# A change to a kernel

A Trainium2 kernel in raw Bass. Each change is traced through the code before it is run; then its result is given, and at the end why.

## The inputs

From the reference program:

~~~python
D_MODEL = 1024
BATCH = 1
SEQ = 256
DEPTH = 2
PLE_DIM = 256
N_NORMS = 6
EPS = 1e-6
D_RNN = 1024
N_RNN_BLOCKS = 16
RNN_BLOCK = D_RNN // N_RNN_BLOCKS
CONV_WIDTH = 4
LRU_C = 8.0
N_DIFF_HEADS = 8
DIFF_HEAD_DIM = 64
DIFF_V_DIM = 2 * DIFF_HEAD_DIM
D_QK = N_DIFF_HEADS * 2 * DIFF_HEAD_DIM
D_ATTN = N_DIFF_HEADS * DIFF_V_DIM
ROPE_THETA = 10000.0
Q_BLOCK = 128
D_FF = 3584
N_EXPERTS = 8
TOP_K = 2
N_DENSE_LAYERS = (DEPTH + 1) // 2
N_MOE_LAYERS = DEPTH // 2
D_IN = 2 * D_RNN + 2 * D_QK + D_ATTN + 2 * D_MODEL
SPLIT_POINTS = (D_RNN, 2 * D_RNN, 2 * D_RNN + D_QK, 2 * D_RNN + 2 * D_QK,
                2 * D_RNN + 2 * D_QK + D_ATTN, 2 * D_RNN + 2 * D_QK + D_ATTN + D_MODEL)
kernel_name = 'hybrid_rglru_diffattn_moe_block'
~~~

The reference program's inputs, by name, type and shape:

~~~text
x: float32 [1, 256, 1024]
p: float32 [2, 1, 256, 256]
positions: int32 [1, 256]
norm_g: float32 [2, 6, 1024]
w_in: float32 [2, 1024, 7168]
conv_w: float32 [2, 4, 1024]
conv_b: float32 [2, 1024]
lru_wa: float32 [2, 16, 64, 64]
lru_ba: float32 [2, 1024]
lru_wx: float32 [2, 16, 64, 64]
lru_bx: float32 [2, 1024]
lru_lam: float32 [2, 1024]
diff_lambda: float32 [2, 4, 64]
subln_g: float32 [2, 128]
w_proj_a: float32 [2, 1024, 1024]
w_proj_b: float32 [2, 1024, 1024]
w_out: float32 [2, 1024, 1024]
ffn_w_gate: float32 [1, 1024, 3584]
ffn_w_up: float32 [1, 1024, 3584]
ffn_w_down: float32 [1, 3584, 1024]
router_w: float32 [1, 1024, 8]
moe_w_gate: float32 [1, 8, 1024, 3584]
moe_w_up: float32 [1, 8, 1024, 3584]
moe_w_down: float32 [1, 8, 3584, 1024]
ple_w_proj: float32 [2, 256, 1024]
ple_w_gate: float32 [2, 1024, 1024]
~~~

## The kernel

This version passes the check below. Parts that the changes do not touch are left out, as marked.

~~~python
import math
from contextlib import ExitStack
import numpy as np
import concourse.bass as bass
from concourse import mybir
ALU = mybir.AluOpType
ACT = mybir.ActivationFunctionType
AX = mybir.AxisListType
F32 = mybir.dt.float32
F32R = mybir.dt.float32r
I32 = mybir.dt.int32
P = 128
D = 1024
SEQ = 256
DEPTH = 2
KT = D // P
# ... lines 17 to 20 left out
EPS = 1e-6
HEADS = 8
HD = 64
# ... lines 24 to 50 left out
def bass_hybrid_rglru_diffattn_moe(nc, x, p, positions, norm_g, w_in, conv_w, conv_b, lru_wa, lru_ba, lru_wx,
# ... lines 52 to 55 left out
    with ctx:
        base0 = 16512
        cursor = [base0]
        def at(name, off, shape, dt=F32):
            return nc.alloc_sbuf_tensor_at(name, shape, dt, offset=off)
        def keep(name, shape, dt=F32):
            off = cursor[0]
            size = 4 * int(np.prod(shape[1:]))
            cursor[0] = off + (size + 31) // 32 * 32
            return at(name, off, shape, dt)
        raw = [keep(f"raw{i}", [P, CH]) for i in range(RAW)]
        whi = [keep(f"whi{i}", [P, CH], F32R) for i in range(SPL)]
        wlo = [keep(f"wlo{i}", [P, CH], F32R) for i in range(SPL)]
        XF = keep("XF", [P, KT, SEQ])
        PF = keep("PF", [P, DEPTH, PKT, SEQ])
        IDENT = keep("IDENT", [P, P])
        SWAP = keep("SWAP", [P, P])
        ONES = keep("ONES", [P, P])
        BEFORE = keep("BEFORE", [P, P])
        IOTA = keep("IOTA", [P, P])
        MASK = keep("MASK", [P, SEQ])
        COS = keep("COS", [P, SEQ])
        SIN = keep("SIN", [P, SEQ])
        V1 = keep("V1", [P, 98])
        V2 = keep("V2", [P, P])
        SPLAM = keep("SPLAM", [P, DEPTH * KT])
        GSUB = keep("GSUB", [P, DEPTH])
        NLAM = keep("NLAM", [P, DEPTH])
        EPSC = keep("EPSC", [P, 1])
        RW = keep("RW", [P, KT, EXPERTS])
        STD = keep("STD", [P, SEQ])
        RINV = keep("RINV", [P, SEQ])
        RCOL = keep("RCOL", [P, BLK])
        JUNK = keep("JUNK", [P, 1])
        SM = keep("SM", [P, 160])
        RT = keep("RT", [P, 18, BLK, EXPERTS])
        AMX = keep("AMX", [P, 2, 4])
        ASUM = keep("ASUM", [P, 2, 4])
        AR = keep("AR", [P, 2, 4])
        JR = keep("JR", [P, BLK, MAX_JOBS + 1])
        JC = keep("JC", [P, BLK, MAX_JOBS + 1])
        JINFO = keep("JINFO", [P, 4], I32)
        arena = cursor[0]
        KB = 1024
        end = 229344
        a0 = arena
        HH = at("HH", a0, [P, KT, SEQ], F32R)
        HL = at("HL", a0 + 8 * KB, [P, KT, SEQ], F32R)
        o_rin = a0 + 16 * KB
        RIN = at("RIN", o_rin, [P, KT, SEQ + 3])
        o_bd = o_rin + 8 * KB + 128
        BD = at("BD", o_bd, [P, 2, KT, P])
        YAH = at("YAH", o_rin, [P, KT, SEQ], F32R)
        YAL = at("YAL", o_bd, [P, KT, SEQ], F32R)
# ... lines 110 to 128 stand in the diff
        QS = at("QS", o_sga + 4 * KB, [P, 2, SEQ])
        COSR = at("COSR", o_sga + 6 * KB, [P, SEQ])
        SINR = at("SINR", o_sga + 7 * KB, [P, SEQ])
        top = o_sga + 8 * KB
        assert top <= end, (top, end)
        OALL, MSALL = Q, K
        YBH, YBL = HH, HL
        Z, ZSQ, HF = Q, K, at("HF", o_q + 16 * KB, [P, KT, SEQ])
        FH = at("FH", a0 + 16 * KB, [P, FT, SEQ], F32R)
        FL = at("FL", a0 + 44 * KB, [P, FT, SEQ], F32R)
        FS = at("FS", a0 + 72 * KB, [P, 2, 512])
        FA = at("FA", a0 + 76 * KB, [P, 2, 512])
        PP = (at("PP0", o_rt, [P, KT, SEQ]), at("PP1", o_q + 16 * KB, [P, KT, SEQ]))
        PG = at("PG", o_rt + 8 * KB, [P, 2, 512])
        PHI = at("PHI", o_rt + 12 * KB, [P, PKT, SEQ], F32R)
        PLO = at("PLO", o_rt + 14 * KB, [P, PKT, SEQ], F32R)
        HTH = at("HTH", a0, [P, BLK, D], F32R)
        HTL = at("HTL", a0 + 8 * KB, [P, BLK, D], F32R)
        XGH = at("XGH", a0 + 16 * KB, [P, KT, TOKENS], F32R)
        XGL = at("XGL", a0 + 20 * KB, [P, KT, TOKENS], F32R)
        ATH = at("ATH", a0 + 24 * KB, [P, FT, TOKENS], F32R)
        ATL = at("ATL", a0 + 38 * KB, [P, FT, TOKENS], F32R)
        o_m = a0 + 52 * KB
        FACC = at("FACC", o_q, [P, KT, SEQ])
        o_m = o_sga
        MS = at("MS", a0 + 52 * KB, [P, 2, 512])
        DSEL = at("DSEL", o_m, [P, BLK, TOKENS], F32R)
        DC = at("DC", o_m + 1 * KB, [P, BLK, TOKENS])
        S = at("S", o_m + 2 * KB, [P, SEQ])
        MA = at("MA", o_q + 8 * KB, [P, 2, 512])
        Y = at("Y", o_m + 4 * KB, [P, D])
        assert a0 + 56 * KB <= o_q
        XT = at("XT", o_q, [P, BLK, D])
        PT = at("PT", o_rt, [P, DEPTH * BLK, PLE])
        R1 = at("R1", o_rt + 4 * KB, [98, P])
        R2 = at("R2", o_rt + 5 * KB, [P, P])
        DL = at("DL", o_rt + 6 * KB, [P, DEPTH * 4, HD])
        POSI = at("POSI", o_gel, [P, SEQ], I32)
        POSF = at("POSF", o_gel + KB, [P, SEQ])
        TT = at("TT", o_gel + 2 * KB, [P, 4, SEQ])
        IFR = at("IFR", o_gel + 6 * KB, [P, 1])
        OT = at("OT", a0, [P, BLK, D])
        B = [ctx.enter_context(nc.psum_tensor(f"bank{i}", [P, 512], F32)) for i in range(8)]
        def sem(name):
            return ctx.enter_context(nc.semaphore(name))
        s_w = [sem(f"s_w{i}") for i in range(RAW)]
        s_hi = sem("s_hi")
        s_lo = sem("s_lo")
        s_pe = sem("s_pe")
        s_ld1 = sem("s_ld1")
        s_ld2 = sem("s_ld2")
        s_ldx = sem("s_ldx")
        s_bd = sem("s_bd")
        s_bdz = sem("s_bdz")
        s_pool = sem("s_pool")
        s_ac = sem("s_ac")
        s_dc = sem("s_dc")
        s_tp = sem("s_tp")
        s_tc = sem("s_tc")
        s_r0 = sem("s_r0")
        s_r1 = sem("s_r1")
        s_c0 = sem("s_c0")
        s_c1 = sem("s_c1")
        s_c2 = sem("s_c2")
        s_eva = sem("s_eva")
        s_evd = sem("s_evd")
        s_u = sem("s_u")
# ... lines 196 to 205 stand in the diff
        s_ge = sem("s_ge")
        s_tg = sem("s_tg")
        s_y = sem("s_y")
        s_yh = sem("s_yh")
        s_ya = sem("s_ya")
        s_qt = sem("s_qt")
        s_qs = sem("s_qs")
        s_qr = sem("s_qr")
        s_sc = sem("s_sc")
        s_mx = sem("s_mx")
        s_ex = sem("s_ex")
        s_df = sem("s_df")
        s_wt = sem("s_wt")
        s_wc = sem("s_wc")
# ... lines 220 to 225 stand in the diff
        s_ybh = sem("s_ybh")
        s_yb = sem("s_yb")
        s_m = sem("s_m")
        s_mh = sem("s_mh")
        s_ml = sem("s_ml")
        s_zq = sem("s_zq")
        s_zp = sem("s_zp")
        s_zm = sem("s_zm")
        s_zs = sem("s_zs")
        s_xn = sem("s_xn")
        s_xq = sem("s_xq")
        s_xm = sem("s_xm")
        s_xs = sem("s_xs")
        s_hf = sem("s_hf")
        s_hh = sem("s_hh")
        s_hl = sem("s_hl")
        f_g = sem("f_g")
        f_u = sem("f_u")
        f_s = sem("f_s")
        f_a = sem("f_a")
        f_h = sem("f_h")
        f_l = sem("f_l")
        s_ph = sem("s_ph")
        s_pl = sem("s_pl")
        s_pp = sem("s_pp")
        s_pr = sem("s_pr")
        s_pg = sem("s_pg")
        r_lg = sem("r_lg")
        r_d = sem("r_d")
        r_e = sem("r_e")
        r_sel = sem("r_sel")
        r_rk = sem("r_rk")
        r_j = sem("r_j")
        r_tp = sem("r_tp")
        r_th = sem("r_th")
        r_tl = sem("r_tl")
        m_z = sem("m_z")
        m_s = sem("m_s")
        m_a = sem("m_a")
        m_t = sem("m_t")
        m_th = sem("m_th")
        m_tl = sem("m_tl")
        m_d = sem("m_d")
        m_dc = sem("m_dc")
        m_p7 = sem("m_p7")
        m_b7 = sem("m_b7")
# ... lines 272 to 351 left out
        def _(pool):
# ... lines 353 to 357 left out
            pool.memset(EPSC[:, :], EPS).then_inc(s_pool, 1)
            pool.memset(RIN[:, :, 0:3], 0.0).then_inc(s_pool, 1)
# ... lines 360 to 385 left out
            pool.memset(RIN[:, :, 0:3], 0.0).then_inc(s_bdz, 1)
# ... lines 387 to 393 left out
        def _(act):
            chain = [0]
            def link(ins):
                chain[0] += 1
                ins.then_inc(s_ac, 1)
                act.wait_ge(s_ac, chain[0])
# ... lines 400 to 417 left out
            def hi(b, jobs=0):
                act.wait_ge(s_w[b % RAW], 16 * (b // RAW + 1) + 16 * (FFN // RAW) * jobs)
                for e in range(2):
# ... lines 421 to 423 left out
                    nc.scalar.activation(whi[b % SPL][:, r], raw[b % RAW][:, r], ACT.Copy).then_inc(s_hi, 1)
# ... lines 425 to 432 left out
            def gained(m):
                layer, n = m // 3, 2 * (m % 3)
                for i in range(4):
                    act.wait_ge(s_xn, 4 * m + i + 1)
                    for t in (2 * i, 2 * i + 1):
                        ins = nc.scalar.activation(HH[:, t, :], XF[:, t, :], ACT.Copy, scale=gcol(layer, n, t))
                    ins.then_inc(s_hh, 1)
            def root(m):
                act.wait_ge(s_xm, m + 1)
                nc.scalar.activation(STD[:, :], B[7][:, 0:SEQ], ACT.Sqrt, bias=EPSC[:, 0:1],
                                     scale=1.0 / D).then_inc(s_xs, 1)
            for n in range(4):
                act.wait_ge(s_tp, n + 1)
                nc.scalar.activation(XF[:, 2 * n:2 * n + 2, :], B[n][:, :].rearrange("p (t s) -> p t s", t=2),
                                     ACT.Copy).then_inc(s_xn, 1)
            act.wait_ge(s_tp, 5)
            nc.scalar.activation(V1[:, :], B[6][:, 0:98], ACT.Copy).then_inc(s_tc, 1)
            nc.scalar.activation(V2[:, :], B[6][:, 128:256], ACT.Copy).then_inc(s_tc, 1)
# ... lines 451 to 454 left out
            for b in range(1, SPL):
                hi(b)
            act.wait_ge(s_c0, 1)
            nc.scalar.activation(SM[:, 0:16], SM[:, 16:32], ACT.Exp).then_inc(s_c1, 1)
            nc.scalar.activation(SM[:, 64:68], SM[:, 68:72], ACT.Exp).then_inc(s_c1, 1)
            for n in range(2):
                act.wait_ge(s_tp, 6 + n)
                nc.scalar.activation(PF[:, n, :, :], B[4 + n][:, :].rearrange("p (t s) -> p t s", t=2),
                                     ACT.Copy).then_inc(s_tc, 1)
            act.wait_ge(s_r0, 1)
            nc.scalar.activation(SIN[:, :], TT[:, 0, :], ACT.Sin).then_inc(s_r1, 1)
            nc.scalar.activation(COS[:, :], TT[:, 1, :], ACT.Sin).then_inc(s_r1, 1)
            def sqrt_set():
                nc.scalar.activation(JUNK[:, :], EPSC[:, :], ACT.Sqrt)
            def postnorm(n):
                sqrt_set()
                act.wait_ge(s_zm, n + 1)
                nc.scalar.activation(STD[:, :], B[3][:, 0:SEQ], ACT.Sqrt, bias=EPSC[:, 0:1],
                                     scale=1.0 / D).then_inc(s_zs, 1)
            def pair(t, i):
                return t[:, 2 * i:2 * i + 2, :]
            def bank2(n):
                return B[n][:, :].rearrange("p (t s) -> p t s", t=2)
            def gate_functions(layer, j):
                for t in (2 * j, 2 * j + 1):
                    act.wait_ge(s_gt, KT * layer + t + 1)
                    bank = B[3 if t % 2 == 0 else 7]
                    col = layer * KT + t
                    link(nc.scalar.activation(T2[:, t, :], bank[:, 0:SEQ], ACT.Sigmoid, bias=V2[:, 80 + col:81 + col]))
                    nc.scalar.activation(IG[:, t, :], bank[:, SEQ:], ACT.Sigmoid, bias=V2[:, 96 + col:97 + col])
                    if layer == 0 and t == 0:
                        act.wait_ge(s_c2, 1)
                    ins = nc.scalar.activation(T2[:, t, :], T2[:, t, :], ACT.Tanh, scale=SPLAM[:, col:col + 1])
                    ins.then_inc(s_ga, 1)
            def mixer(layer):
                b = BASE[layer]
                for c in range(MIX):
                    hi(b + c + SPL)
                    if c == 0:
                        root(3 * layer)
                    if 4 <= c < 12:
                        i = c - 4
                        n = 8 * layer + i
                        if i >= 2:
                            act.wait_ge(s_qr, n - 1)
                        nc.scalar.activation(QT[:, i % 2, :, :], bank2(c % 3), ACT.Copy).then_inc(s_eva, 1)
# ... lines 501 to 507 stand in the diff
                                                       scale=RCOL[:, k:k + 1])
                        ins.then_inc(s_eva, 1)
                    elif c == 20:
                        act.wait_ge(s_evd, evd(layer, 19))
                        nc.scalar.activation(GEL[:, :, :], GEL[:, :, :], ACT.Gelu_apprx_tanh).then_inc(s_ge, 1)
                    elif c == 22:
                        act.wait_ge(s_y, layer + 1)
                        nc.scalar.activation(YAH[:, :, :], GEL[:, :, :], ACT.Copy).then_inc(s_yh, 1)
                    elif c >= 36:
                        i = c - 36
                        nc.scalar.activation(pair(Z, i), bank2(c % 3), ACT.Copy)
                        nc.scalar.activation(pair(ZSQ, i), bank2(c % 3), ACT.Square).then_inc(s_eva, 1)
                    if 2 <= c < 6:
# ... lines 521 to 532 stand in the diff
                        act.wait_ge(s_mx, n + 1)
                        sc, q = SC[:, h % 2, :], h % 2
                        for m in range(2):
                            nc.scalar.activation(sc[:, P * m:P * m + P], sc[:, P * m:P * m + P], ACT.Exp,
                                                 bias=AMX[:, q, m:m + 1], scale=HD ** -0.5,
                                                 accum_out=ASUM[:, q, m:m + 1])
                        for m in range(2):
                            r = sc[:, SEQ * (m + 1):SEQ * (m + 2)]
                            ins = nc.scalar.activation(r, r, ACT.Exp, bias=AMX[:, q, 2 + m:3 + m], scale=HD ** -0.5,
                                                       accum_out=ASUM[:, q, 2 + m:3 + m])
                        ins.then_inc(s_ex, 1)
                    if 21 <= c < 29:
                        i = c - 21
                        dst = pair(SGA, i) if i < 4 else pair(SGB, i - 4)
                        act.wait_ge(s_evd, evd(layer, c - 1))
                        nc.scalar.activation(dst, dst, ACT.Tanh, scale=0.5).then_inc(s_tg, 1)
                    h = c - 16
                    if 0 <= h < HEADS:
                        n = HEADS * layer + h
                        act.wait_ge(s_wt, n + 1)
                        if h >= 2:
                            act.wait_ge(s_o, n - 1)
                        nc.scalar.activation(WT[:, h % 2, :], B[6][:, 0:384], ACT.Copy).then_inc(s_wc, 1)
                    h = c - 17
                    if 0 <= h < HEADS:
                        n = HEADS * layer + h
                        act.wait_ge(s_o, n + 1)
                        if h >= 2:
                            act.wait_ge(s_om, n - 1)
                        nc.scalar.activation(OALL[:, h, :], B[7][:, 0:SEQ], ACT.Copy)
                        nc.scalar.activation(OSQ[:, h % 2, :], B[7][:, 0:SEQ], ACT.Square).then_inc(s_oc, 1)
                    h = c - 18
# ... lines 565 to 576 stand in the diff
                        nc.scalar.activation(YBH[:, 4 * g:4 * g + 4, :], OALL[:, 4 * g:4 * g + 4, :],
                                             ACT.Copy).then_inc(s_ybh, 1)
                    if 32 <= c < 36:
                        i = c - 32
                        act.wait_ge(s_m, 4 * layer + i + 1)
                        nc.scalar.activation(pair(YAH, i), pair(SGB, i), ACT.Copy, scale=0.5).then_inc(s_mh, 1)
            def split_p(layer):
                nc.scalar.activation(PHI[:, :, :], PF[:, layer, :, :], ACT.Copy).then_inc(s_ph, 1)
            def embed(b, layer, bank):
                hi(b + SPL)
                for n in range(4):
                    ins = nc.scalar.activation(pair(PP[layer], n), bank2(bank + n), ACT.Copy)
                ins.then_inc(s_pp, 1)
            def embed_gates(b, jobs, layer, z0):
                for i in range(4):
                    if i < 1 or not layer:
                        hi(b + i + SPL, jobs)
                    if i == 0:
                        root(3 * layer + 2)
                    act.wait_ge(s_pr, 4 * layer + i + 1)
                    nc.scalar.activation(PG[:, i % 2, :], PG[:, i % 2, :], ACT.Sigmoid).then_inc(s_pg, 1)
                    if i >= 1:
                        square_z(z0 + i, i - 1, Z)
                square_z(z0 + 4, 3, Z)
            def square_z(n, i, z):
                act.wait_ge(s_zp, n)
                nc.scalar.activation(pair(ZSQ, i), pair(z, i), ACT.Square).then_inc(s_zq, 1)
            mixer(0)
            postnorm(0)
            gained(1)
            squares(1)
            def dense(s, b, it):
                for n in range(2):
                    nb = b + n + SPL
                    act.wait_ge(s_w[nb % RAW], 16 * (nb // RAW + 1) + 32 * it)
                    for e in range(2):
                        act.wait_ge(s_pe, 2 * (b + n) + e + 1 + 24 * it)
                        r = slice(HC * e, HC * e + HC)
                        nc.scalar.activation(whi[nb % SPL][:, r], raw[nb % RAW][:, r], ACT.Copy).then_inc(s_hi, 1)
                    if n == 0 and isinstance(s, int) and s == 0:
                        root(1)
                q = (b - FFN0) // 2 % 2
                act.wait_ge(f_g, s + 3)
                nc.scalar.activation(FS[:, q, :], FS[:, q, :], ACT.Silu).then_inc(f_s, 1)
                act.wait_ge(f_a, s + 3)
                nc.scalar.activation(FH[:, bass.ds(2 * s, 2), :] if not isinstance(s, int) else pair(FH, s),
                                     FA[:, q, :].rearrange("p (t s) -> p t s", t=2), ACT.Copy).then_inc(f_h, 1)
            for s in range(2):
                dense(s, FFN0 + 2 * s, 0)
            with act.Fori(0, 2) as it:
                nc.scalar.activation(JUNK[:, :], EPSC[:, :], ACT.Silu)
# ... lines 628 to 647 left out
            for n in range(4):
                act.wait_ge(r_tp, n + 1)
                nc.scalar.activation(HTH[:, n // 2, 512 * (n % 2):512 * (n % 2) + 512], B[R_BANK[n]][:, :],
                                     ACT.Copy).then_inc(r_th, 1)
# ... lines 652 to 654 left out
            for u in range(2):
                act.wait_ge(m_p7, u + 1)
                nc.scalar.activation(XGH[:, 4 * u:4 * u + 4, :], B[7][:, :].rearrange("p (t s) -> p t s", t=4),
                                     ACT.Copy).then_inc(m_b7, 1)
            act.wait_ge(r_j, 1)
            jobs = act.value_load(JINFO[0:1, 0:1], min_val=EXPERTS, max_val=MAX_JOBS)
            with act.Fori(0, jobs) as j:
                nc.scalar.activation(JUNK[:, :], EPSC[:, :], ACT.Silu)
                for c in range(FFN):
# ... lines 664 to 668 left out
                    if c % 4 == 2 and 6 <= c <= 30:
                        f = (c - 6) // 4
                        act.wait_ge(m_t, 7 * j + f + 1)
                        nc.scalar.activation(ATH[:, 4 * f:4 * f + 4, :], B[6][:, :].rearrange("p (t s) -> p t s", t=4),
                                             ACT.Copy).then_inc(m_th, 1)
                    if c in GATHER[:2]:
                        u = GATHER.index(c)
                        act.wait_ge(m_p7, 4 + U7 * j + 5 + u + 1)
                        nc.scalar.activation(XGH[:, 4 * u:4 * u + 4, :],
                                             B[7][:, :].rearrange("p (t s) -> p t s", t=4), ACT.Copy).then_inc(m_b7, 1)
                nc.scalar.activation(Y[:, 0:512], B[4][:, :], ACT.Copy).then_inc(m_y0, 1)
# ... lines 680 to 686 left out
            for n in range(4):
                act.wait_ge(s_ot, n + 1)
                nc.scalar.activation(OT[:, n // 2, 512 * (n % 2):512 * (n % 2) + 512], B[n][:, :],
                                     ACT.Copy).then_inc(s_oo, 1)
        @block.vector
        def _(dve):
# ... lines 693 to 697 left out
            def link(ins):
                dve.wait_ge(s_dc, mark(ins))
# ... lines 700 to 718 left out
                    dve.wait_ge(s_tc, 2)
                for i in range(4):
                    dve.wait_ge(s_hh, 4 * (m if m < 4 else m - 1) + i + 1)
                    for t in (2 * i, 2 * i + 1):
                        ins = v.scalar_tensor_tensor(out=HL[:, t, :], in0=XF[:, t, :], scalar=gcol(layer, n, t),
                                                     in1=HH[:, t, :].bitcast(F32), op0=ALU.mult, op1=ALU.subtract)
                    ins.then_inc(s_hl, 1)
            def inverse(m):
                dve.wait_ge(s_xs, m + 1)
                link(v.reciprocal(RINV[:, :], STD[:, :]))
            def scaled(dst, src):
                return v.tensor_tensor(dst, src, RINV[:, :].unsqueeze(1).to_broadcast([P, 2, SEQ]), ALU.mult)
            def postnorm(n, z):
                layer, g = n // 3, 2 * (n % 3) + 1
                dve.wait_ge(s_zs, n + 1)
                link(v.reciprocal(RINV2[:, :], STD[:, :]))
                done = []
                def normal(i):
                    for t in (2 * i, 2 * i + 1):
                        ins = v.scalar_tensor_tensor(out=z[:, t, :], in0=z[:, t, :], scalar=gcol(layer, g, t),
                                                     in1=RINV2[:, :], op0=ALU.mult, op1=ALU.mult)
                    done.append(mark(ins))
                def add(i):
                    dve.wait_ge(s_dc, done[i])
                    v.tensor_tensor(pair(XF, i), pair(XF, i), pair(z, i), ALU.add).then_inc(s_xn, 1)
                normal(0)
                for i in range(1, 4):
                    normal(i)
                    add(i - 1)
                add(3)
            def convolve(layer, j):
                link(scaled(RIN[:, 2 * j:2 * j + 2, 3:], bank2(j % 3)))
                dve.sem_inc(s_evd, 1)
                if j == 0:
                    dve.wait_ge(s_bdz if layer else s_pool, 3 if layer else 15)
                for tap in range(4):
                    for t in (2 * j, 2 * j + 1):
                        w = V2[:, (layer * 4 + tap) * KT + t:(layer * 4 + tap) * KT + t + 1]
                        u = U[:, t, :]
                        r = RIN[:, t, tap:tap + SEQ]
                        if tap == 0:
                            col = 64 + layer * KT + t
                            ins = v.tensor_scalar(u, r, w, V2[:, col:col + 1], ALU.mult, ALU.add)
                        else:
                            ins = v.scalar_tensor_tensor(out=u, in0=r, scalar=w, in1=u, op0=ALU.mult, op1=ALU.add)
                    if tap < 3:
# ... lines 765 to 790 stand in the diff
                v.tensor_tensor(COSR[:, :], COS[:, :], RINV[:, :], ALU.mult)
                link(v.tensor_tensor(SINR[:, :], SIN[:, :], RINV[:, :], ALU.mult))
            def rotate(layer, i):
                n = 8 * layer + i
                dst = pair(Q, i) if i < 4 else pair(K, i - 4)
                cos, sin = (t[:, :].unsqueeze(1).to_broadcast([P, 2, SEQ]) for t in (COSR, SINR))
                dve.wait_ge(s_qs, n + 1)
                v.tensor_tensor(QS[:, :, :], bank2(6), sin, ALU.mult)
                link(v.tensor_tensor(dst, QT[:, i % 2, :, :], cos, ALU.mult))
                v.tensor_tensor(dst, dst, QS[:, :, :], ALU.add).then_inc(s_qr, 1)
            def mask_max(layer, h):
                n, q = HEADS * layer + h, h % 2
                dve.wait_ge(s_sc, n + 1)
                if h >= 2:
                    dve.wait_ge(s_wt, n - 1)
                for m in range(2):
                    v.tensor_tensor_reduce(SC[:, q, P * m:P * m + P], B[4 + m][:, 0:P], MASK[:, P:SEQ], 1.0,
                                           -3e38, ALU.add, ALU.max, AMX[:, q, m:m + 1])
                for m in range(2):
                    ins = v.tensor_tensor_reduce(SC[:, q, SEQ * (m + 1):SEQ * (m + 2)], B[4 + m][:, P:P + SEQ],
                                                 MASK[:, :], 1.0, -3e38, ALU.add, ALU.max, AMX[:, q, 2 + m:3 + m])
                link(ins)
                v.tensor_scalar(AMX[:, q, :], AMX[:, q, :], -HD ** -0.5, None, ALU.mult).then_inc(s_mx, 1)
            def difference(layer, h):
                n, q = HEADS * layer + h, h % 2
                dve.wait_ge(s_ex, n + 1)
                link(v.reciprocal(AR[:, q, :], ASUM[:, q, :]))
                odd = AR[:, q, :].rearrange("p (b m) -> p b m", m=2)[:, :, 1]
                v.tensor_scalar(odd, odd, NLAM[:, layer:layer + 1], None, ALU.mult)
                for b, r in ((0, SC[:, q, 0:P]), (1, SC[:, q, SEQ:2 * SEQ])):
                    ins = v.tensor_scalar(r, r, AR[:, q, 2 * b:2 * b + 1], None, ALU.mult)
                link(ins)
                v.scalar_tensor_tensor(out=SC[:, q, 0:P], in0=SC[:, q, P:2 * P], scalar=AR[:, q, 1:2],
                                       in1=SC[:, q, 0:P], op0=ALU.mult, op1=ALU.add)
                v.scalar_tensor_tensor(out=SC[:, q, SEQ:2 * SEQ], in0=SC[:, q, 2 * SEQ:3 * SEQ],
                                       scalar=AR[:, q, 3:4], in1=SC[:, q, SEQ:2 * SEQ], op0=ALU.mult,
                                       op1=ALU.add).then_inc(s_df, 1)
# ... lines 828 to 834 stand in the diff
                dve.wait_ge(s_ybh, 2 * layer + g + 1)
                r = lambda t: t[:, 4 * g:4 * g + 4, :]
                v.tensor_tensor(r(YBL), r(OALL), r(YBH).bitcast(F32), ALU.subtract).then_inc(s_yb, 1)
            def mixer(layer):
                b = BASE[layer]
                for c in range(MIX):
                    lo(b + c + SPL)
                    if c == 0:
                        inverse(3 * layer)
                        dve.sem_inc(s_ri, 1)
                    if c < 4:
                        convolve(layer, c)
                    if c == 4:
                        tables_scaled(layer)
                        dve.wait_ge(s_rt, layer + 1)
                        for k in range(BLK):
                            ins = v.tensor_copy(RCOL[:, k:k + 1], B[6][:, P * k:P * k + 1])
# ... lines 852 to 860 stand in the diff
                            dve.wait_ge(s_qr, 8 * layer + 8)
                        scaled(pair(SGA, c - 20), bank2(c % 3)).then_inc(s_evd, 1)
                    if 24 <= c < 28:
                        if c == 24:
                            dve.wait_ge(s_ya, layer + 1)
                        scaled(pair(SGB, c - 24), bank2(c % 3)).then_inc(s_evd, 1)
                    if c == 21:
# ... lines 868 to 873 stand in the diff
                    if 14 <= c < 22:
                        mask_max(layer, c - 14)
                    if 15 <= c < 23:
                        difference(layer, c - 15)
                    if 28 <= c < 32:
                        i = c - 28
                        if i == 0:
# ... lines 881 to 886 stand in the diff
                        split_heads(layer, c - 30)
                    if 32 <= c < 36:
                        i = c - 32
                        v.scalar_tensor_tensor(out=pair(SGB, i), in0=pair(SGB, i), scalar=1.0, in1=bank2(c % 3),
                                               op0=ALU.add, op1=ALU.mult).then_inc(s_evd, 1)
                        dve.wait_ge(s_evd, evd(layer, c))
                        v.tensor_tensor(pair(SGB, i), pair(SGB, i), pair(SGA, i), ALU.add).then_inc(s_m, 1)
                        dve.wait_ge(s_mh, 4 * layer + i + 1)
                        v.scalar_tensor_tensor(out=pair(YAL, i), in0=pair(SGB, i), scalar=0.5,
                                               in1=pair(YAH, i).bitcast(F32), op0=ALU.mult,
                                               op1=ALU.subtract).then_inc(s_ml, 1)
            def split_p(layer):
                dve.wait_ge(s_ph, layer + 1)
                v.tensor_tensor(PLO[:, :, :], PF[:, layer, :, :], PHI[:, :, :].bitcast(F32),
                                ALU.subtract).then_inc(s_pl, 1)
            def embed_gates(b, jobs, layer):
                for i in range(4):
                    if i < 1 or not layer:
                        lo(b + i + SPL, jobs)
                    else:
                        dve.wait_ge(s_pe, 2 * (b + i + 1) + 2 * FFN * jobs)
                    if i == 0:
                        inverse(3 * layer + 2)
                        dve.wait_ge(s_pp, layer + 1)
                    scaled(PG[:, i % 2, :].rearrange("p (t s) -> p t s", t=2), bank2(4 + i)).then_inc(s_pr, 1)
                    dve.wait_ge(s_pg, 4 * layer + i + 1)
                    v.tensor_tensor(pair(Z, i), PG[:, i % 2, :].rearrange("p (t s) -> p t s", t=2), pair(PP[layer], i),
                                    ALU.mult).then_inc(s_zp, 1)
            lo(0)
            gained(0)
            for b in range(1, SPL):
                lo(b)
            dve.wait_ge(s_ld2, 16 * N_LD2)
            link(v.tensor_copy(POSF[:, :], POSI[:, :]))
            link(v.tensor_scalar(TT[:, 0, :], POSF[:, :], IFR[:, 0:1], None, ALU.mult))
            magic = 1.5 * 2.0 ** 23
            link(v.tensor_scalar(TT[:, 1, :], TT[:, 0, :], 1.0 / (2 * math.pi), None, ALU.mult))
            link(v.tensor_scalar(TT[:, 1, :], TT[:, 1, :], magic, None, ALU.add))
            link(v.tensor_scalar(TT[:, 1, :], TT[:, 1, :], -magic, None, ALU.add))
            c1 = 6.28125
            c2 = math.floor((2 * math.pi - c1) * 2.0 ** 20) / 2.0 ** 20
            c3 = 2 * math.pi - c1 - c2
            for c in (c1, c2, c3):
                link(v.scalar_tensor_tensor(out=TT[:, 0, :], in0=TT[:, 1, :], scalar=-c, in1=TT[:, 0, :],
                                            op0=ALU.mult, op1=ALU.add))
            link(v.tensor_scalar(TT[:, 0, :], TT[:, 0, :], 3.1415925, -3.1415925, ALU.min, ALU.max))
            link(v.scalar_tensor_tensor(out=TT[:, 2, :], in0=TT[:, 0, :], scalar=-1.0, in1=TT[:, 0, :],
                                        op0=ALU.mult, op1=ALU.max))
            v.tensor_scalar(TT[:, 1, :], TT[:, 2, :], -1.0, math.pi / 2, ALU.mult, ALU.add).then_inc(s_r0, 1)
# ... lines 936 to 942 left out
            v.tensor_reduce(SM[:, 68:72], TT[:, 3, :].rearrange("p (a d) -> p a d", a=4), AX.X,
                            ALU.add).then_inc(s_c0, 1)
            dve.wait_ge(s_c1, 2)
            for layer in range(DEPTH):
# ... lines 947 to 949 left out
                v.tensor_scalar(NLAM[:, layer:layer + 1], NLAM[:, layer:layer + 1], -init, None, ALU.add)
                v.tensor_scalar(GSUB[:, layer:layer + 1], V1[:, 96 + layer:97 + layer], 1.0 - init, None, ALU.mult)
            y, s1, s2, poly = SM[:, 0:16], SM[:, 72:88], SM[:, 88:104], SM[:, 104:120]
            link(v.tensor_scalar(s1, y, 2.0, None, ALU.add))
            link(v.reciprocal(s1, s1))
# ... lines 955 to 957 left out
            for n in (15, 13, 11, 9, 7, 5, 3):
                link(v.scalar_tensor_tensor(out=poly, in0=poly, scalar=1.0 / n, in1=s2, op0=ALU.add, op1=ALU.mult))
            link(v.scalar_tensor_tensor(out=poly, in0=poly, scalar=1.0, in1=s1, op0=ALU.add, op1=ALU.mult))
            link(v.scalar_tensor_tensor(out=poly, in0=poly, scalar=2.0, in1=SM[:, 32:48], op0=ALU.mult, op1=ALU.add))
# ... lines 962 to 1009 left out
            link(v.reciprocal(RINV[:, :], STD[:, :]))
# ... lines 1011 to 1022 left out
            for b in range(BLK):
                v.tensor_scalar(desc[:, b, :], IOTA[:, 0:EXPERTS], -1.0, float(EXPERTS), ALU.mult, ALU.add)
# ... lines 1025 to 1027 left out
            for one, top in ((O1, M1), (O2, M2)):
# ... lines 1029 to 1033 left out
                link(v.scalar_tensor_tensor(out=rt(LG), in0=rt(one), scalar=-3e38, in1=rt(LG), op0=ALU.mult,
                                            op1=ALU.add))
            v.tensor_tensor(SM[:, 50:52].rearrange("p (b e) -> p b e", b=BLK), rt1(M2), rt1(M1),
                            ALU.subtract).then_inc(r_d, 1)
            v.tensor_tensor(rt(SEL), rt(O1), rt(O2), ALU.add).then_inc(r_sel, 1)
# ... lines 1039 to 1046 left out
            link(v.scalar_tensor_tensor(out=rt(RK), in0=B[0][:, 0:16].rearrange("p (b e) -> p b e", b=BLK),
                                        scalar=1.0, in1=rt(SEL), op0=ALU.add, op1=ALU.mult))
            link(v.tensor_scalar(JR[:, :, 0:EXPERTS], rt(RK), -1.0, None, ALU.add))
# ... lines 1050 to 1057 left out
            link(v.tensor_scalar(rt1(W1), ex, 1.0, None, ALU.add))
            link(v.reciprocal(rt1(W1), rt1(W1)))
# ... lines 1060 to 1062 left out
            link(v.tensor_tensor(rt(COMB), rt(COMB), rt(TMP), ALU.add))
# ... lines 1064 to 1067 left out
            link(v.tensor_tensor_scan(count, over, RT[:, TMP, 0, :], 0.0, ALU.add, ALU.add))
            link(v.tensor_scalar(SM[:, 140:141], count[:, EXPERTS - 1:EXPERTS], float(EXPERTS), None, ALU.add))
            for e in range(MAX_EXTRA):
# ... lines 1071 to 1073 left out
                link(v.tensor_tensor_reduce(junk, mt, IOTA[:, 0:EXPERTS], 1.0, 0.0, ALU.mult, ALU.add,
                                            SM[:, 141 + e:142 + e]))
                for b in range(BLK):
                    link(v.tensor_scalar(RT[:, W1, b, :], JR[:, b, 0:EXPERTS], -float(TOKENS), None, ALU.add))
                    link(v.tensor_tensor_reduce(junk, mt, RT[:, W1, b, :], 1.0, 0.0, ALU.mult, ALU.add,
                                                JR[:, b, EXPERTS + e:EXPERTS + e + 1]))
                    link(v.tensor_tensor_reduce(junk, mt, RT[:, COMB, b, :], 1.0, 0.0, ALU.mult, ALU.add,
# ... lines 1081 to 1089 left out
            with dve.Fori(0, jobs) as j:
                for c in range(FFN):
# ... lines 1092 to 1097 left out
                    if c in SCATTER:
# ... lines 1099 to 1102 left out
                        v.tensor_tensor(pair(FACC, i), pair(FACC, i), bank2(7), ALU.add).then_inc(m_b7, 1)
# ... lines 1104 to 1124 left out
            for i in range(4):
                dve.wait_ge(m_p7, 4 + U7 * jobs + i + 1)
                v.tensor_tensor(pair(FACC, i), pair(FACC, i), bank2(i), ALU.add).then_inc(s_zp, 1)
# ... lines 1128 to 1133 left out
        def _(pe):
# ... lines 1135 to 1203 left out
            def gate_products(layer, t):
# ... lines 1205 to 1209 left out
                if t >= 2:
                    pe.wait_ge(s_ga, n - 1)
                bank = B[3 if t % 2 == 0 else 7]
                for kind in range(2):
                    ins = mm(bank[:, SEQ * kind:SEQ * kind + SEQ], BD[:, kind, t, :], U[:, t, :],
# ... lines 1215 to 1224 left out
            def scores(layer, h):
                n = HEADS * layer + h
# ... lines 1227 to 1237 left out
            def turn(layer, h):
                n = HEADS * layer + h
# ... lines 1240 to 1242 left out
                sc = SC[:, h % 2, :]
                for i, c in enumerate((0, SEQ, SEQ + P)):
                    ins = nc.tensor.transpose(B[6][:, P * i:P * i + P], sc[:, c:c + P], IDENT[:, :])
                ins.then_inc(s_wt, 1)
            def values(layer, h):
                n = HEADS * layer + h
# ... lines 1249 to 1254 left out
                mm(B[7][:, 0:SEQ], V[:, 0, c], WT[:, h % 2, 0:SEQ], start=True, stop=False, skip_group_check=True)
                mm(B[7][:, P:SEQ], V[:, 1, c], WT[:, h % 2, SEQ:SEQ + P], start=False, stop=True,
                   skip_group_check=True).then_inc(s_o, 1)
            def head_square(layer, h):
                n = HEADS * layer + h
                pe.wait_ge(s_oc, n + 1)
                if h:
                    pe.wait_ge(s_oe, n)
                mm(B[3][:, 0:SEQ], ONES[:, :], OSQ[:, h % 2, :], start=True, stop=True).then_inc(s_om, 1)
            def mixer(layer):
                b = BASE[layer]
                for c in range(MIX):
# ... lines 1267 to 1274 left out
                    elif c < 28:
                        ready = lambda k: pe.wait_ge(s_hl, 12 * layer + k // 2 + 1) if k % 2 == 0 else None
                        chunk8(b + c, (HH, HL), bank, ready if c == 0 else None)
                    elif c < 32:
# ... lines 1279 to 1281 left out
                    elif c < 36:
# ... lines 1283 to 1491 left out
~~~

## The check

Each version is built for the chip and then run in the instruction-level simulator with its race detector on. The run must end, and the outputs must be finite and agree with the reference within bounds. A version can fail by a data race, a semaphore race, a deadlock, NaN or inf, wrong values, a read of memory that it has not written, or a refusal by the build. The simulator fills memory that was never written with NaN and refuses most reads of bytes that still belong to an earlier tile.

## Change 1, to the kernel above

~~~diff
--- before.py
+++ after.py
@@ -110,19 +110,19 @@
         o_rt = o_bd + 8 * KB
         T2 = at("T2", o_rt, [P, KT, SEQ])
         IG = at("IG", o_rt + 8 * KB, [P, KT, SEQ])
-        SC = at("SC", o_rt, [P, 2, 3 * SEQ])
-        WT = at("WT", o_rt + 6 * KB, [P, 2, 3 * P])
-        OSQ = at("OSQ", o_rt + 9 * KB, [P, 2, SEQ])
+        SC = at("SC", o_bd, [P, 2, 3 * SEQ])
+        WT = at("WT", o_rt, [P, 2, 3 * P])
+        OSQ = at("OSQ", o_rt + 8 * KB, [P, 2, SEQ])
         o_gel = o_rt + 16 * KB
         GEL = at("GEL", o_gel, [P, KT, SEQ])
         SGB = at("SGB", o_gel, [P, KT, SEQ])
         U = at("U", o_gel, [P, KT, SEQ])
+        SQ = at("SQ", o_gel, [P, KT, SEQ])
         RINV2 = at("RINV2", o_gel, [P, SEQ])
         o_q = o_gel + 8 * KB
         Q = at("Q", o_q, [P, KT, SEQ])
         K = at("K", o_q + 8 * KB, [P, KT, SEQ])
         V = at("V", o_q + 16 * KB, [P, BLK, D])
-        SQ = at("SQ", o_q + 16 * KB, [P, KT, SEQ])
         o_sga = o_q + 24 * KB
         SGA = at("SGA", o_sga, [P, KT, SEQ])
         QT = at("QT", o_sga, [P, 2, 2, SEQ])
@@ -196,10 +196,10 @@
         s_gt = sem("s_gt")
         s_ga = sem("s_ga")
         s_sq = sem("s_sq")
+        s_iu = sem("s_iu")
         s_den = sem("s_den")
-        s_sc2 = sem("s_sc2")
+        s_bl = sem("s_bl")
         s_al = sem("s_al")
-        s_bl = sem("s_bl")
         s_ri = sem("s_ri")
         s_rt = sem("s_rt")
         s_rc = sem("s_rc")
@@ -220,6 +220,7 @@
         s_o = sem("s_o")
         s_oc = sem("s_oc")
         s_om = sem("s_om")
+        s_or = sem("s_or")
         s_oe = sem("s_oe")
         s_os = sem("s_os")
         s_yf = sem("s_yf")
@@ -501,7 +502,6 @@
                     elif 12 <= c < 16:
                         if c == 12:
                             act.wait_ge(s_rc, layer + 1)
-                            act.wait_ge(s_bl, layer + 1)
                         for k in range(BLK):
                             ins = nc.scalar.activation(V[:, k, 256 * (c - 12):256 * (c - 11)],
                                                        B[c % 3][:, 256 * k:256 * k + 256], ACT.Copy,
@@ -521,12 +521,15 @@
                         gate_functions(layer, c - 2)
                     if c == 6:
                         act.wait_ge(s_ga, KT * (layer + 1))
+                        act.wait_ge(s_iu, layer + 1)
                         nc.scalar.activation(SQ[:, :, :], T2[:, :, :], ACT.Sqrt).then_inc(s_sq, 1)
                     if c == 7:
                         nc.scalar.activation(T2[:, :, :], T2[:, :, :], ACT.Copy, bias=1.0).then_inc(s_den, 1)
-                    if c == 10:
-                        act.wait_ge(s_sc2, layer + 1)
-                        nc.scalar.activation(T2[:, :, :], T2[:, :, :], ACT.Copy, bias=-1.0, scale=2.0).then_inc(s_al, 1)
+                    if c in (12, 16):
+                        g = (c - 12) // 4
+                        act.wait_ge(s_bl, KT * layer + 4 * g + 4)
+                        r = T2[:, 4 * g:4 * g + 4, :]
+                        nc.scalar.activation(r, r, ACT.Copy, bias=-1.0, scale=2.0).then_inc(s_al, 1)
                     h = c - 14
                     if 0 <= h < HEADS:
                         n = HEADS * layer + h
@@ -565,12 +568,13 @@
                     if 0 <= h < HEADS:
                         n = HEADS * layer + h
                         act.wait_ge(s_om, n + 1)
-                        nc.scalar.activation(MSALL[:, h, :], B[3][:, 0:SEQ], ACT.Copy).then_inc(s_oe, 1)
+                        nc.scalar.activation(MSALL[:, h, :], B[3][:, 0:SEQ], ACT.Copy, bias=EPS,
+                                             scale=1.0 / P).then_inc(s_oe, 1)
                     if c == 28:
-                        act.wait_ge(s_oe, HEADS * (layer + 1))
+                        act.wait_ge(s_or, HEADS * (layer + 1))
                         for g in range(2):
                             r = MSALL[:, 4 * g:4 * g + 4, :]
-                            nc.scalar.activation(r, r, ACT.Sqrt, bias=EPSC[:, 0:1], scale=1.0 / P).then_inc(s_os, 1)
+                            nc.scalar.activation(r, r, ACT.Sqrt).then_inc(s_os, 1)
                     if c in (29, 30):
                         g = c - 29
                         act.wait_ge(s_yf, 2 * layer + g + 1)
@@ -765,26 +769,24 @@
                         link(ins)
                     else:
                         ins.then_inc(s_u, 1)
-            def recurrence(layer, step):
-                if step == 0:
-                    dve.wait_ge(s_ga, KT * (layer + 1))
-                    v.tensor_tensor(IG[:, :, :], IG[:, :, :], U[:, :, :], ALU.mult)
-                elif step == 1:
+            def input_gates(layer):
+                dve.wait_ge(s_ga, KT * (layer + 1))
+                v.tensor_tensor(IG[:, :, :], IG[:, :, :], U[:, :, :], ALU.mult).then_inc(s_iu, 1)
+            def recurrence_input(layer, i):
+                if i == 0:
                     dve.wait_ge(s_den, layer + 1)
-                    link(v.reciprocal(T2[:, :, :], T2[:, :, :]))
-                elif step == 2:
                     dve.wait_ge(s_sq, layer + 1)
-                    v.scalar_tensor_tensor(out=SQ[:, :, :], in0=SQ[:, :, :], scalar=2.0, in1=T2[:, :, :],
-                                           op0=ALU.mult, op1=ALU.mult).then_inc(s_sc2, 1)
-                elif step == 3:
-                    dve.wait_ge(s_sc2, layer + 1)
-                    v.tensor_tensor(IG[:, :, :], IG[:, :, :], SQ[:, :, :], ALU.mult).then_inc(s_bl, 1)
-                else:
-                    dve.wait_ge(s_bl, layer + 1)
-                    dve.wait_ge(s_al, layer + 1)
-                    for t in range(4 * (step - 4), 4 * (step - 3)):
-                        ins = v.tensor_tensor_scan(RIN[:, t, 3:], T2[:, t, :], IG[:, t, :], 0.0, ALU.mult, ALU.add)
-                    link(ins)
+                    dve.wait_ge(s_iu, layer + 1)
+                link(v.reciprocal(T2[:, i, :], T2[:, i, :]))
+                link(v.scalar_tensor_tensor(out=SQ[:, i, :], in0=SQ[:, i, :], scalar=2.0, in1=T2[:, i, :],
+                                            op0=ALU.mult, op1=ALU.mult))
+                v.tensor_tensor(IG[:, i, :], IG[:, i, :], SQ[:, i, :], ALU.mult).then_inc(s_bl, 1)
+            def scan(layer, g):
+                dve.wait_ge(s_bl, KT * layer + 4 * g + 4)
+                dve.wait_ge(s_al, 2 * layer + g + 1)
+                for i in range(4 * g, 4 * g + 4):
+                    ins = v.tensor_tensor_scan(RIN[:, i, 3:], T2[:, i, :], IG[:, i, :], 0.0, ALU.mult, ALU.add)
+                link(ins)
             def tables_scaled(layer):
                 if layer == 0:
                     dve.wait_ge(s_r1, 2)
@@ -828,7 +830,6 @@
             def normalise_heads(layer, g):
                 ms, o = (t[:, 4 * g:4 * g + 4, :] for t in (MSALL, OALL))
                 dve.wait_ge(s_os, 2 * layer + g + 1)
-                link(v.reciprocal(ms, ms))
                 v.scalar_tensor_tensor(out=o, in0=o, scalar=GSUB[:, layer:layer + 1], in1=ms, op0=ALU.mult,
                                        op1=ALU.mult).then_inc(s_yf, 1)
             def split_heads(layer, g):
@@ -852,9 +853,15 @@
                         ins.then_inc(s_rc, 1)
                     if 5 <= c < 13:
                         rotate(layer, c - 5)
-                    if 7 <= c < 13:
-                        recurrence(layer, c - 7)
+                    if c == 6:
+                        input_gates(layer)
+                    if 8 <= c < 16:
+                        recurrence_input(layer, c - 8)
+                    if c in (13, 17):
+                        scan(layer, (c - 13) // 4)
                     if 16 <= c < 20:
+                        if c == 16:
+                            dve.wait_ge(s_bl, KT * (layer + 1))
                         scaled(pair(GEL, c - 16), bank2(c % 3)).then_inc(s_evd, 1)
                     if 20 <= c < 24:
                         if c == 20:
@@ -868,6 +875,7 @@
                         dve.wait_ge(s_ge, layer + 1)
                         v.tensor_tensor(GEL[:, :, :], RIN[:, :, 3:], GEL[:, :, :], ALU.mult).then_inc(s_y, 1)
                     if c == 23:
+                        dve.wait_ge(s_wt, HEADS * (layer + 1))
                         dve.wait_ge(s_yh, layer + 1)
                         v.tensor_tensor(YAL[:, :, :], GEL[:, :, :], YAH[:, :, :].bitcast(F32),
                                         ALU.subtract).then_inc(s_ya, 1)
@@ -881,6 +889,10 @@
                             dve.wait_ge(s_tg, 8 * layer + 8)
                         v.scalar_tensor_tensor(out=pair(SGA, i), in0=pair(SGA, i), scalar=1.0, in1=bank2(c % 3),
                                                op0=ALU.add, op1=ALU.mult).then_inc(s_evd, 1)
+                    if 19 <= c < 27:
+                        h = c - 19
+                        dve.wait_ge(s_oe, HEADS * layer + h + 1)
+                        v.reciprocal(MSALL[:, h, :], MSALL[:, h, :]).then_inc(s_or, 1)
                     if c in (28, 29):
                         normalise_heads(layer, c - 28)
                     if c in (30, 31):
~~~

### Trace

1. The diff, hunk by hunk.
 - Layout: SC moves to `o_bd`, WT to `o_rt`, OSQ to `o_rt + 8 * KB`, SQ from `o_q + 16 * KB` to `o_gel`.
 - Semaphores: `s_iu` and `s_or` are added, `s_sc2` goes, `s_bl` moves.
 - ACT c=12: the `s_bl` wait before V goes. c=6 gains an `s_iu` wait. The c=10 alpha rewrite becomes two halves of T2 at c=12 and 16.
 - ACT head evacuation: the MSALL copy takes `bias=EPS, scale=1.0 / P`. c=28 waits on `s_or` and takes a plain Sqrt.
 - DVE: `recurrence` becomes `input_gates` (c=6), `recurrence_input` (c=8..15) and `scan` (c=13, 17). `normalise_heads` loses its reciprocal.
 - DVE: GEL at c=16 waits `s_bl`; YAL at c=23 waits `s_wt`; c=19..26 adds a reciprocal per head with `s_or`.

2. SC on BD. RIN takes 8·259·4 = 8288 bytes, and `o_bd` is 8320 past `o_rin`, so RIN does not reach SC. SC needs 2·768·4 = 6144 bytes of an 8192-byte region shared with BD and YAL. Can `mask_max` (DVE c=14) write while PE still reads BD? `input_gates` at DVE c=6 waits `s_ga, KT * (layer + 1)`; each `s_ga` follows ACT's `s_gt` wait for that tile's gate product. All BD reads therefore end before c=14. The layer 1 reload of BD is left out; FH covers the same bytes in between.

3. SC against YAL. YAL is written at DVE c=23, while the last reader of SC is `turn(7)` on PE. The new `dve.wait_ge(s_wt, HEADS * (layer + 1))` asks for 8, then 16. `turn` increments once per head, so 8 means every transpose is complete. Head 7's `difference` is at DVE c=22, before the wait, and ACT c=23 needs the same count for its WT copy. No circle appears here.

4. WT on T2. WT is 2·384·4 = 3072 bytes, that is T2 tiles 0, 1 and 2. ACT writes half 0 at c=16 and half 1 at c=17. Are tiles 0..3 still wanted? `scan(layer, 0)` reads them at DVE c=13 and ends in `link`. ACT's copy waits `s_wt, n + 1`; that transpose follows `s_df` from `difference(0)` at DVE c=15, issued after the link. The omitted head of `turn` must hold the `s_df` wait, since its input is that result. Tiles 4..7 begin at 4096, so alpha's second half and `scan(1)` never meet WT.

5. OSQ on IG. OSQ takes 2048 bytes, IG tiles 0 and 1. ACT writes it from c=17 after `s_o`, which follows WT and so also follows `scan(0)`. `scan(1)` reads IG tiles 4..7, at 12 KB and up: disjoint.

6. SQ on U, GEL, SGB and RINV2. ACT writes SQ at c=6, after its own `s_ga` count of 8 (PE has finished with U) and `s_iu` (DVE's product with U has finished). The next overwrite is GEL at DVE c=16, after `s_bl` 8, which covers the last read of SQ. With SQ gone from V's bytes, V at c=12 has nothing of SQ's to protect, so dropping that wait exposes nothing.

7. Could the `s_iu` wait stall ACT c=6? DVE c=6 does `lo`, then `rotate(1)` needing `s_qs` 2, whose QT copy is ACT c=5, then `input_gates` needing the gates that end at ACT c=5. In ACT c=6, `hi` and the QT copy precede the wait. ACT c=7 already waits `s_qr` for `rotate(1)` before its QT copy, so the dependence only moves slightly earlier. PE's placement of the swap is left out; nothing printed makes it need ACT c=7.

8. The recurrence by hand, layer 0.
 - i=0 (DVE c=8): `s_den` 1 from ACT c=7, `s_sq` 1 from c=6, `s_iu` 1. Reciprocal, link, SQ product, link, IG product, `s_bl` = 1.
 - i=3 (c=11): `s_bl` = 4. ACT c=12 then writes T2 0..3 after DVE's reads are complete, `s_al` = 1, and `scan(0)` at DVE c=13 passes on 4 and 1.
 - i=7 (c=15): `s_bl` = 8. ACT c=16 gives `s_al` = 2, and `scan(1)` at c=17 passes.
 - Layer 1 uses thresholds 12 and 16, with `s_al` 3 and 4.
 Each semaphore has one incrementing engine in the printed lines. T2 as t gives 2/(1+t)−1 and 2·sqrt(t)/(1+t), the same mathematics as before.

9. Does ACT c=16 wait on something behind it? `recurrence_input(7)` stands before `mask_max(1)` and `difference(0)` in DVE c=15; `difference(0)` needs `s_ex` 1 from ACT c=14. ACT c=16's WT copy wants `s_df` 1, also DVE c=15. Forward everywhere.

10. Consumers of RIN: the product at DVE c=21 follows `scan(1)` at c=17, whose link makes the results visible. ACT writes YAH over RIN only after `s_y`.

11. Head norms. ACT c=18+h copies mean square plus EPS into MSALL; DVE c=19+h waits `s_oe` h+1 and inverts in place; ACT c=28 waits `s_or` 8 and takes Sqrt. That is 1/sqrt(ms/P+eps), what `normalise_heads` now multiplies by without its old reciprocal. `s_oe` to `s_or` also orders ACT's own write before its Sqrt. An immediate bias on Copy was already used with `bias=1.0`; by the Trainium skill's ScalarE page, scale and bias may be immediates.

12. Does the DVE wait at c=19 hold up what produces it? It sits after that trip's `mask_max` and `difference`. `s_om` 1 must be met for ACT to finish c=18, before ACT's `hi` of c=19, which DVE's `lo` of c=19 consumes. So `s_om` 1 can rest only on DVE up to c=18. The last, h=7, is ACT c=25 and DVE c=26, before c=28. No cycle.

13. Race visibility on DVE. The Trainium skill's VectorE page says the drain does not make a same-engine read-after-write safe. The new chains answer it: links between reciprocal, SQ product and IG product; `s_bl` before the scan; `s_iu` before IG is read; `s_os` before MSALL is read.

14. Weighing. The moved buffers carry the danger, above all SC under YAL, closed by the `s_wt` wait at c=23, and WT under T2, closed by the link in `scan` through `s_df` and `s_wt`. What remains is omitted PE and pool text that could name `s_bl` or time the BD reload. The forecast is that the version passes.

Verdict before the run: it passes the check (chance of passing: 88 in 100).

### Result

The version passed the check.

## Why change 1 passed

A near version failed with a data race:

~~~text
RaceCondition: Single-core race (core 0)
READ(T2_96) without proper synchronization with prior op WRITE(SC_98) which is Activation instruction #125, but this READ is only synchronized with Activation instructions through #120.
Prior Instruction I-1625 : ACT Activation out=[dt.float32@SC_98_set+1024:[[1536, 128], [1, 256]], dt.float32@ASUM_85_set+6:[[8, 128], [1, 1]]] in=[dt.float32@SC_98_set+1024:[[1536, 128], [1, 256]], dt.float32@AMX_84_set+6:[[8, 128], [1, 1]], 0.125, 0] func=ActivationFunctionType.Exp 
[cut]
~~~

From that version to this one:

~~~diff
--- before.py
+++ after.py
@@ -111,7 +111,7 @@
         T2 = at("T2", o_rt, [P, KT, SEQ])
         IG = at("IG", o_rt + 8 * KB, [P, KT, SEQ])
-        SC = at("SC", o_rt, [P, 2, 3 * SEQ])
-        WT = at("WT", o_rt + 6 * KB, [P, 2, 3 * P])
-        OSQ = at("OSQ", o_rt + 9 * KB, [P, 2, SEQ])
+        SC = at("SC", o_bd, [P, 2, 3 * SEQ])
+        WT = at("WT", o_rt, [P, 2, 3 * P])
+        OSQ = at("OSQ", o_rt + 8 * KB, [P, 2, SEQ])
         o_gel = o_rt + 16 * KB
         GEL = at("GEL", o_gel, [P, KT, SEQ])
@@ -876,4 +876,5 @@
                         v.tensor_tensor(GEL[:, :, :], RIN[:, :, 3:], GEL[:, :, :], ALU.mult).then_inc(s_y, 1)
                     if c == 23:
+                        dve.wait_ge(s_wt, HEADS * (layer + 1))
                         dve.wait_ge(s_yh, layer + 1)
                         v.tensor_tensor(YAL[:, :, :], GEL[:, :, :], YAH[:, :, :].bitcast(F32),
~~~

The change's spread-out recurrence keeps T2 live longer. `recurrence_input` runs at DVE c=8..15, alpha is formed at ACT c=12 and 16, and scans run at DVE c=13 and 17. Attention starts inside that span, with `mask_max` at DVE c=14. The line that removes the reported race is `SC = at("SC", o_bd, ...)`; WT had to move as well, since its old place at `o_rt + 6 * KB` lies on T2 tiles 6 and 7, which `scan(1)` still reads.

The near version had the same schedule but left SC at `o_rt`, on T2. The message's write at `SC_98_set+1024` is 768 + 256, so half q=1, r with m=0. Beside `AMX_84_set+6` (4 + 2), that is an odd head's second-loop Exp. Element 1024 is the start of T2 tile 4. The write is likely head 1's at ACT c=15, and the reader, which the cut message does not identify, is likely the second alpha copy at ACT c=16. `mask_max(1)` at DVE c=15 would already have overwritten tiles 3..5.

In the kernel before the change the same overlap was safe: the last recurrence step ran at DVE c=12 and ended in `link(ins)`, before c=14.

Moving SC to `o_bd` puts it under YAL, hence `dve.wait_ge(s_wt, HEADS * (layer + 1))` at c=23. Removing only that wait: not run. The deciding rule, that bytes shared by two names need an ordering between their accesses, comes from the message and the offsets.

On a chip. No chip run of this version is shown, and a pass in the simulator leaves that open.

The trace in hindsight. Steps 2 to 5 decide it: they place SC, WT and OSQ against BD, YAL, T2 and IG. The trace does not say why SC had to leave T2, which is what the near run shows, but step 2's new address and step 4's tile count for WT cover it. Steps 2, 4, 7 and 12 rest partly on left-out lines: the BD reload, the head of `turn`, PE's placement of the swap, and the body of `lo`. The pass settles those doubts for the simulator only: no race and no deadlock was reported.

To carry over. When a computation is spread over later trips of a software pipeline, list every buffer aliased to its operands and compare the new last read with the alias's first write; when the alias is moved, repeat this for the bytes it moves onto.
